# A change to a kernel

A Trainium2 kernel in Tile. Each change is traced through the code before it is run; then its result is given, and at the end why.

## The inputs

From the reference program:

~~~python
D_MODEL = 2048
BATCH = 1
SEQ = 256
DEPTH = 2
HEAD_DIM = 64
MIX_WIDTH = D_MODEL
A_WIDTH = MIX_WIDTH // 2
A_HEADS = A_WIDTH // HEAD_DIM
A_KV_HEADS = A_HEADS // 4
WINDOW = 128
B_WIDTH = MIX_WIDTH - A_WIDTH
POOL_WINDOWS = (2, 4, 8, 16)
POOL_GROUPS = len(POOL_WINDOWS)
POOL_GW = B_WIDTH // POOL_GROUPS
C_WIDTH = MIX_WIDTH // 2
C_HEADS = 4
C_DV = C_WIDTH // C_HEADS
C_DQK = C_DV // 2
C_CONV = 4
C_CHUNK = 64
FORGET_BIAS = 3.0
D_WIDTH = MIX_WIDTH - C_WIDTH
D_HEADS = D_WIDTH // HEAD_DIM
D_KV_HEADS = D_HEADS // 4
MOBA_BLOCK = 256
MOBA_TOPK = 3
MOBA_QCHUNK = 32
D_FF = 5632
FFN_CONV = 3
NORM_EPS = 1e-6
NEG_INF = -1e30
EVEN_IN = A_WIDTH + 2 * A_KV_HEADS * HEAD_DIM + B_WIDTH
ODD_IN = 2 * C_HEADS * C_DQK + 2 * C_WIDTH + 2 * C_HEADS + D_WIDTH + 2 * D_KV_HEADS * HEAD_DIM
N_EVEN = (DEPTH + 1) // 2
N_ODD = DEPTH // 2
kernel_name = 'hybrid_swa_pool_mlstm_moba_block'
_drawn_inputs = setup_inputs
def setup_inputs(seed: int = 0) -> dict:
    key = jax.random.key(seed)
    ks = jax.random.split(key, 25)
    D = D_MODEL
    def nrm(k, shape, s):
        return s * jax.random.normal(k, shape, jnp.float32)
    def gain(k, shape):
        return 1.0 + nrm(k, shape, 0.05)
    return {
        'x': nrm(ks[0], (BATCH, SEQ, D), 1.0),
        'c': nrm(ks[1], (BATCH, D), 1.0),
        'ada_w': nrm(ks[2], (DEPTH, D, 6 * D), D ** -0.5),
        'ada_b': nrm(ks[3], (DEPTH, 6 * D), 0.02),
        'norm_mix_pre': gain(ks[4], (DEPTH, D)),
        'norm_mix_post': gain(ks[5], (DEPTH, D)),
        'norm_ffn_pre': gain(ks[6], (DEPTH, D)),
        'norm_ffn_post': gain(ks[7], (DEPTH, D)),
        'ffn_w_up': nrm(ks[8], (DEPTH, D, 2 * D_FF), D ** -0.5),
        'ffn_conv_w': nrm(ks[9], (DEPTH, FFN_CONV, D_FF), FFN_CONV ** -0.5),
        'ffn_conv_b': nrm(ks[10], (DEPTH, D_FF), 0.02),
        'ffn_w_down': nrm(ks[11], (DEPTH, D_FF, D), D_FF ** -0.5),
        'ev_w_in': nrm(ks[12], (N_EVEN, D, EVEN_IN), D ** -0.5),
        'ev_w_out': nrm(ks[13], (N_EVEN, MIX_WIDTH, D), MIX_WIDTH ** -0.5),
        'ev_sinks': nrm(ks[14], (N_EVEN, A_HEADS), 1.0),
        'ev_pool_w': nrm(ks[15], (N_EVEN, POOL_GROUPS, POOL_GW, POOL_GW), POOL_GW ** -0.5),
        'ev_pool_b': nrm(ks[16], (N_EVEN, POOL_GROUPS, POOL_GW), 0.02),
        'ev_pool_scale': gain(ks[17], (N_EVEN, B_WIDTH)),
        'od_w_in': nrm(ks[18], (N_ODD, D, ODD_IN), D ** -0.5),
        'od_w_out': nrm(ks[19], (N_ODD, MIX_WIDTH, D), MIX_WIDTH ** -0.5),
        'od_conv_w': nrm(ks[20], (N_ODD, C_CONV, 2 * C_HEADS * C_DQK), C_CONV ** -0.5),
        'od_conv_b': nrm(ks[21], (N_ODD, 2 * C_HEADS * C_DQK), 0.02),
        'od_gate_b': jnp.concatenate([nrm(ks[22], (N_ODD, C_HEADS), 0.1),
                                      FORGET_BIAS + nrm(ks[23], (N_ODD, C_HEADS), 0.1)], axis=-1),
        'od_mh_norm': gain(ks[24], (N_ODD, C_WIDTH)),
    }
def setup_inputs(seed=0):
    import zlib
    import numpy as np
    out = dict(_drawn_inputs(seed))
    spreads = {}
    factors = {'ffn_conv_b': 6.084, 'ev_pool_b': 5.836, 'od_conv_b': 8.0, 'od_mh_norm': 13.896}
    for name, (base, spread) in spreads.items():
        noise = np.random.default_rng([zlib.crc32(name.encode()), seed]).standard_normal(out[name].shape)
        drawn = base * np.exp(spread * noise) if base else spread * noise
        out[name] = __import__('jax').numpy.asarray(drawn.astype(out[name].dtype))
    for name, factor in factors.items():
        out[name] = (out[name] * factor).astype(out[name].dtype)
    return out
~~~

## The kernel

This version passes the check below.

~~~python
from contextlib import ExitStack
import numpy as np
import concourse.bass as bass
import concourse.tile as tile
from concourse import mybir
from concourse._compat import with_exitstack
F32 = mybir.dt.float32
F32R = mybir.dt.float32r
AF = mybir.ActivationFunctionType
OP = mybir.AluOpType
AX = mybir.AxisListType
PSUM = bass.MemoryType.PSUM
D = 2048
T = 256
NK = D // 128
FF = 5632
NF = FF // 128
EPS = 1e-6
FAR = -2.6e32
FF_CHUNKS = ((0, 16), (16, 16), (32, 12))
N0 = 12
SH_M, SC_M, GT_M, SH_F, SC_F, GT_F = range(6)
DVE_ADA = ([(0, GT_M, b) for b in range(NK)] + [(0, s, b) for b in range(8, NK) for s in (SC_F, SH_F)]
           + [(0, GT_F, b) for b in range(NK)]
           + [(1, s, b) for s in (SC_M, SH_M, GT_M, SC_F, SH_F, GT_F) for b in range(NK)])
PAIRS = [(8 * t + j, 8 * t + 4 + j) for t in range(2) for j in range(4)]
HEADS = np.array([64 * h + e for pr in PAIRS for h in pr for e in range(64)])
def cols(v):
    return v.reshape(-1, 128).T
def w_tiles(w):
    k, m = w.shape
    return w.reshape(k // 128, 128, m // 128, 128).transpose(2, 1, 0, 3)
def w_halves(w):
    k, m = w.shape
    return w.reshape(2, 8, 128, m // 256, 256).transpose(3, 0, 2, 1, 4).reshape(-1, 128, 8, 256)
def w_quarters(w):
    k, m = w.shape
    w = w.reshape(4, 4, 128, m // 512, 4, 128).transpose(0, 3, 2, 4, 1, 5)
    return w.reshape(4, m // 512, 128, 16, 128)
def w_moving(w):
    k, m = w.shape
    return w.reshape(k // 512, 4, 128, m // 512, 512).transpose(3, 0, 2, 1, 4)
def ada_quarters(sc, sh):
    w = np.stack([sc.reshape(D, 4, 4, 4, 32), sh.reshape(D, 4, 4, 4, 32)], axis=4)
    w = w.transpose(1, 0, 3, 4, 2, 5).reshape(4, 8, 2, 128, 1024)
    return w.transpose(0, 1, 3, 2, 4)
class Smalls:
    def __init__(self):
        self.at, self.n = {}, 0
    def add(self, name, n):
        self.at[name] = (self.n, n)
        self.n += n
SM = Smalls()
for l in range(2):
    SM.add(f"ada_b{l}", 96)
    for nm in ("norm_mix_pre", "norm_mix_post", "norm_ffn_pre", "norm_ffn_post"):
        SM.add(f"{nm}{l}", NK)
    SM.add(f"ffn_w{l}", 3 * NF)
    SM.add(f"ffn_b{l}", NF)
SM.add("pool_b", 8)
SM.add("pool_scale", 8)
SM.add("sinks", 16)
SM.add("od_w", 32)
SM.add("od_b", 8)
SM.add("mh", 8)
SM.add("gate_b", 2)
def lay_out(i):
    f = lambda n: np.asarray(i[n])
    a = {}
    a["x"] = f("x")[0]
    c = f("c")[0]
    a["c_col"] = cols(c)
    a["c_row"] = c[None]
    aw = f("ada_w")
    sec = lambda l, s: aw[l][:, s * D:(s + 1) * D]
    a["ada_m"] = ada_quarters(sec(0, SC_M), sec(0, SH_M))
    a["ada_f"] = ada_quarters(sec(0, SC_F), sec(0, SH_F))
    a["ada_dve"] = np.stack([sec(l, s)[:, 128 * b:128 * b + 128].T for l, s, b in DVE_ADA])
    ev = f("ev_w_in")[0]
    a["ev_first"] = w_quarters(np.concatenate([ev[:, 1024:1280], ev[:, :1024][:, HEADS], ev[:, 1536:1792]], axis=1))
    a["ev_v"] = w_halves(ev[:, 1280:1536])
    a["ev_p"] = w_tiles(ev[:, 1792:])
    wo = f("ev_w_out")[0]
    a["ev_out"] = w_moving(np.concatenate([wo[:1024][HEADS], wo[1024:]]))
    a["pool_w"] = f("ev_pool_w")[0].reshape(4, 2, 128, 256).transpose(2, 0, 1, 3)
    od = f("od_w_in")[0]
    a["od_qk"] = w_tiles(od[:, :1024])
    a["od_v"] = w_halves(od[:, 1024:2048])
    a["od_o"] = w_tiles(od[:, 2048:3072])
    g = od[:, 3072:3080]
    z = np.zeros((D, 28), g.dtype)
    a["od_g"] = np.concatenate([g[:, :4], z, g[:, 4:]], axis=1).reshape(NK, 128, 36).transpose(1, 0, 2)
    a["od_q"] = w_tiles(od[:, 3080:4104][:, HEADS])
    a["od_k"] = w_tiles(od[:, 4104:4360])
    a["od_vd"] = w_halves(od[:, 4360:4616])
    wo = f("od_w_out")[0]
    a["od_out"] = w_moving(np.concatenate([wo[1024:][HEADS], wo[:1024]]))
    up, dn = f("ffn_w_up"), f("ffn_w_down")
    a["up"] = np.stack([w_tiles(up[l]) for l in range(2)])
    a["down"] = np.stack([w_moving(dn[l]) for l in range(2)])
    sm = np.zeros((128, SM.n), np.float32)
    def put(name, v):
        o, n = SM.at[name]
        sm[:, o:o + n] = v
    for l in range(2):
        put(f"ada_b{l}", cols(f("ada_b")[l]))
        for nm in ("norm_mix_pre", "norm_mix_post", "norm_ffn_pre", "norm_ffn_post"):
            put(f"{nm}{l}", cols(f(nm)[l]))
        put(f"ffn_w{l}", np.concatenate([cols(f("ffn_conv_w")[l][j]) for j in range(3)], axis=1))
        put(f"ffn_b{l}", cols(f("ffn_conv_b")[l]))
    put("pool_b", cols(f("ev_pool_b")[0].reshape(-1)))
    put("pool_scale", cols(f("ev_pool_scale")[0]))
    put("sinks", np.broadcast_to(f("ev_sinks")[0], (128, 16)))
    put("od_w", np.concatenate([cols(f("od_conv_w")[0][j]) for j in range(4)], axis=1))
    put("od_b", cols(f("od_conv_b")[0]))
    put("mh", cols(f("od_mh_norm")[0]))
    gb = np.zeros((128, 2), np.float32)
    gb[0:4, 0] = f("od_gate_b")[0][:4]
    gb[0:4, 1] = f("od_gate_b")[0][4:]
    put("gate_b", gb)
    a["smalls"] = sm
    return {k: np.ascontiguousarray(v) for k, v in a.items()}
@with_exitstack
def trunk(ctx: ExitStack, tc: tile.TileContext, A, out):
    nc = tc.nc
    const = ctx.enter_context(tc.tile_pool(name="const", bufs=1))
    wst = ctx.enter_context(tc.tile_pool(name="wst", bufs=4))
    whp = ctx.enter_context(tc.tile_pool(name="whp", bufs=6))
    wlp = ctx.enter_context(tc.tile_pool(name="wlp", bufs=5))
    gr = ctx.enter_context(tc.tile_pool(name="gr", bufs=41))
    sml = ctx.enter_context(tc.tile_pool(name="sml", bufs=4))
    pp = ctx.enter_context(tc.tile_pool(name="pp", bufs=8, space=PSUM))
    ALL = slice(None)
    def granule(dt=F32, shape=(128, 2, T)):
        return gr.tile(list(shape), dt, name="g", tag="g")
    def half(name, dt=F32):
        return sml.tile([128, T], dt, name=name, tag="t", bufs=4)
    def bank(shape):
        return pp.tile(list(shape), F32, name="ps", tag="ps")
    smalls = const.tile([128, SM.n], F32, name="smalls")
    c_col = const.tile([128, NK], F32, name="c_col")
    c_rep = const.tile([128, NK, 32], F32, name="c_rep")
    c_row = const.tile([128, D], F32, name="c_row")
    X = [const.tile([128, D], F32, name=f"x{t}") for t in range(2)]
    nc.sync.dma_start(c_col, A["c_col"])
    nc.scalar.activation(c_col, c_col, AF.Silu)
    nc.vector.tensor_copy(c_rep, c_col[:, :, None].to_broadcast([128, NK, 32]))
    def x_part(t, c):
        return X[t][:, 512 * c:512 * c + 512]
    def sm(name, j=None, n=1):
        o, w = SM.at[name]
        return smalls[:, o:o + w] if j is None else smalls[:, o + j:o + j + n]
    ones = const.tile([128, 128], F32, name="ones")
    nc.vector.memset(ones, 1.0)
    ones_r = const.tile([128, 128], F32R, name="ones_r")
    nc.vector.tensor_copy(ones_r, ones)
    ident = const.tile([128, 128], F32, name="ident")
    nc.gpsimd.affine_select(ident, ones, pattern=[[-1, 128]], compare_op=OP.is_equal, fill=0.0,
                            base=0, channel_multiplier=1)
    eps = const.tile([128, 1], F32, name="eps")
    nc.vector.memset(eps, EPS)
    dist = const.tile([128, 384], F32, name="dist")
    def distances(windowed):
        for q0, cs in ((0, slice(0, 128)), (128, slice(128, 384))):
            n = cs.stop - cs.start
            d = dist[:, cs]
            nc.gpsimd.iota(d, pattern=[[1, n]], base=-q0, channel_multiplier=-1, allow_small_or_imprecise_dtypes=True)
            nc.gpsimd.affine_select(d, d, pattern=[[-1, n]], compare_op=OP.is_ge, fill=FAR,
                                    base=q0, channel_multiplier=1)
            if windowed and q0:
                nc.gpsimd.affine_select(d, d, pattern=[[1, n]], compare_op=OP.is_gt, fill=FAR,
                                        base=128 - q0, channel_multiplier=-1)
        return dist
    after = const.tile([128, T], F32, name="after")
    nc.gpsimd.memset(after, 0.0)
    nc.gpsimd.affine_select(after, after, pattern=[[1, T]], compare_op=OP.is_ge, fill=-1e32,
                            base=0, channel_multiplier=-1)
    class Behind:
        gen, pace, due, fillers = iter(()), 0.0, 0.0, []
        def step(self):
            self.due += self.pace
            while self.due >= 1:
                self.due -= 1
                next(self.gen, None)
            for f in list(self.fillers):
                if next(f, 1) == 1:
                    self.fillers.remove(f)
        def fill(self, f):
            self.fillers.append(f)
            return f
        def drain(self, *fs):
            for f in fs:
                for _ in f:
                    pass
                if f in self.fillers:
                    self.fillers.remove(f)
        def finish(self):
            for _ in self.gen:
                pass
    behind = Behind()
    def load(src, shape=(128, NK, 128)):
        w = wst.tile(list(shape), F32, name="w", tag="w")
        nc.sync.dma_start(w, src)
        return w
    def split(src, hi, lo):
        nc.scalar.activation(hi, src, AF.Copy)
        nc.vector.tensor_tensor(lo, src, hi.bitcast(F32), op=OP.subtract)
    def load_split(src, shape=(128, NK, 128)):
        w = load(src, shape)
        n = shape[1]
        parts = []
        for i in range(2):
            a, b = (n // 2) * i, n if i else n // 2
            hi = whp.tile([128, b - a, shape[2]], F32R, name="whi", tag="whi")
            lo = wlp.tile([128, b - a, shape[2]], F32R, name="wlo", tag="wlo")
            split(w[:, a:b, :], hi, lo)
            parts.append((hi, lo))
        behind.step()
        def at(i):
            hi, lo = parts[i // (n // 2) if i < n else 1]
            i %= n // 2
            return hi[:, i, :], lo[:, i, :]
        return at
    def mm3(ps, lhs, rhs, first, last, **kw):
        (lh, ll), (rh, rl) = lhs, rhs
        nc.tensor.matmul(ps, lh, rh, start=first, stop=False, **kw)
        nc.tensor.matmul(ps, lh, rl, start=False, stop=False, **kw)
        nc.tensor.matmul(ps, ll, rh, start=False, stop=last, **kw)
    def products(srcs, act, nk=NK):
        W = [load_split(s, (128, nk, 128)) for s in srcs]
        PS = [bank((128, T)) for _ in srcs]
        for k in range(nk):
            for w, ps in zip(W, PS):
                mm3(ps, w(k), act(k), k == 0, k == nk - 1)
        return PS
    def product(src, act):
        return products([src], act)[0]
    def tok(a, t):
        return tuple(p[:, 128 * t:128 * t + 128] for p in a)
    def product_tok(srcs, act, dst):
        ps = [bank((128, 256)) for _ in range(2)]
        for h, src in enumerate(srcs):
            w = load_split(src, (128, 8, 256))
            for k in range(8):
                for t in range(2):
                    mm3(ps[t], tok(act(8 * h + k), t), w(k), h + k == 0, h == 1 and k == 7)
        for t in range(2):
            nc.scalar.activation(dst[:, t, :], ps[t], AF.Copy)
    mod = {(l, s): const.tile([128, NK], F32, name=f"mod{l}{s}") for l in range(2) for s in range(6)}
    ada_b = lambda l, s: sm(f"ada_b{l}", s * NK, NK)
    def ada_pair(name, q, sc, sh):
        ps = bank((128, 8, 32))
        for k2 in range(8):
            w = load(A[name][q, k2], (128, 2, 1024))
            for r in range(2):
                k = 2 * k2 + r
                for j in range(4):
                    nc.tensor.matmul(ps[32 * j:32 * j + 32], c_rep[:, k, :], w[:, r, 256 * j:256 * j + 256],
                                     start=k == 0, stop=k == NK - 1, tile_position=(0, 32 * j))
            if k2 < 7:
                yield
        tr = sml.tile([128, 8, 32], F32, name="tr", tag="t", bufs=4)
        nc.vector.transpose(tr.rearrange("p a b -> p (a b)"), ps.rearrange("p a b -> p (a b)"))
        c = slice(4 * q, 4 * q + 4)
        for s, a in ((sc, 0), (sh, 4)):
            nc.vector.tensor_tensor(mod[0, s][:, c], tr[:, a:a + 4, 0], ada_b(0, s)[:, c], op=OP.add)
        yield
    def ada_rows(n0, n1):
        for n in range(n0, n1):
            l, s, b = DVE_ADA[n]
            m = mod[l, s][:, b:b + 1]
            w = load(A["ada_dve"][n], (128, 1, D))[:, 0, :]
            nc.vector.scalar_tensor_tensor(w, w, 1.0, c_row, op0=OP.mult, op1=OP.mult, accum_out=m)
            nc.vector.tensor_tensor(m, m, ada_b(l, s)[:, b:b + 1], op=OP.add)
            yield
    def rstd2(ss):
        st = sml.tile([128, 2, 2], F32, name="r2", tag="r2", bufs=3)
        m, r = st[:, 0, :], st[:, 1, :]
        nc.vector.tensor_reduce(m, ss, axis=AX.X, op=OP.add)
        nc.scalar.activation(m, m, AF.Sqrt, bias=eps, scale=1.0 / D)
        nc.vector.reciprocal(r, m)
        return r
    def sums():
        return sml.tile([128, 2, 4], F32, name="ss", tag="ss", bufs=4)
    def square_sum(src, acc):
        nc.scalar.activation(granule(shape=(128, 512)), src, AF.Square, accum_out=acc)
    class Norm:
        def __init__(self, ss, l, sc, sh, gain):
            r = rstd2(ss)
            self.diag = []
            for t in range(2):
                d = sml.tile([128, 128], F32, name="diag", tag="diag", bufs=2)
                nc.vector.tensor_scalar(d, ident, r[:, t:t + 1], None, op0=OP.mult)
                self.diag.append(d)
            self.s = sml.tile([128, NK], F32, name="s", tag="s", bufs=2)
            self.sc, self.b, self.gain = mod[l, sc], mod[l, sh], sm(gain)
            self.H = {}
        def scale(self, c):
            nc.vector.scalar_tensor_tensor(self.s[:, c], self.sc[:, c], 1.0, self.gain[:, c], op0=OP.add, op1=OP.mult)
        def tile(self, k):
            if k not in self.H:
                ps = bank((128, T))
                for t in range(2):
                    nc.tensor.matmul(ps[:, 128 * t:128 * t + 128], X[t][:, 128 * k:128 * k + 128], self.diag[t],
                                     start=True, stop=True)
                h = half("h")
                nc.scalar.activation(h, ps, AF.Identity, scale=self.s[:, k:k + 1], bias=self.b[:, k:k + 1])
                g = granule(F32R)
                nc.vector.tensor_copy(g[:, 0, :], h)
                nc.vector.tensor_tensor(g[:, 1, :], h, g[:, 0, :].bitcast(F32), op=OP.subtract)
                self.H[k] = g[:, 0, :], g[:, 1, :]
            return self.H[k]
    def preload_sqrt(src):
        d = sml.tile([128, 1], F32, name="d", tag="d", bufs=1)
        nc.scalar.activation(d, src, AF.Sqrt)
    class Post:
        def __init__(self, l, gt, gain):
            self.l, self.gt, self.gain = l, gt, gain
            self.Y = {}
            self.ss = sums()
        def gates(self):
            a = sml.tile([128, NK], F32, name="a", tag="a", bufs=1)
            ar = sml.tile([128, 2, NK], F32R, name="ar", tag="ar", bufs=1)
            nc.vector.tensor_tensor(a, mod[self.l, self.gt], sm(self.gain), op=OP.mult)
            nc.vector.tensor_copy(ar[:, 0, :], a)
            nc.vector.tensor_tensor(ar[:, 1, :], a, ar[:, 0, :].bitcast(F32), op=OP.subtract)
            def diagonals(q):
                dg = []
                for e in range(2):
                    dg.append(granule(F32R, (128, 4, 128)))
                    nc.vector.tensor_tensor(dg[e], ident[:, None, :].to_broadcast([128, 4, 128]),
                                            ar[:, e, 4 * q:4 * q + 4].bitcast(F32)[:, :, None].to_broadcast([128, 4, 128]),
                                            op=OP.mult)
                return dg
            dg = diagonals(0)
            yield
            self.row = []
            for q in range(4):
                ps = bank((128, 512))
                for e in range(2):
                    nc.tensor.matmul(ps, ones_r, dg[e].rearrange("p a b -> p (a b)"), start=e == 0, stop=e == 1)
                if q < 3:
                    dg = diagonals(q + 1)
                self.row.append(granule(shape=(128, 512)))
                nc.scalar.activation(self.row[q], ps, AF.Copy)
                yield
        def take(self, c, PS, first, last):
            for t in range(2):
                ps = PS[t]
                if first:
                    self.Y[c, t] = granule(shape=(128, 512))
                y = self.Y[c, t]
                if first and last:
                    square_sum(ps, self.ss[:, t, c:c + 1])
                    nc.vector.tensor_tensor(y, ps, self.row[c], op=OP.mult)
                elif first:
                    nc.scalar.activation(y, ps, AF.Copy)
                else:
                    nc.vector.tensor_tensor(y, ps, y, op=OP.add)
                    if last:
                        square_sum(y, self.ss[:, t, c:c + 1])
                        nc.vector.tensor_tensor(y, y, self.row[c], op=OP.mult)
        def finish(self, each):
            r = rstd2(self.ss)
            for c in range(4):
                for t in range(2):
                    x = x_part(t, c)
                    nc.vector.scalar_tensor_tensor(x, self.Y[c, t], r[:, t:t + 1], x, op0=OP.mult, op1=OP.add)
                    each(t, c, x)
        def finish_norm(self, *norm):
            ss = sums()
            self.finish(lambda t, c, x: square_sum(x, ss[:, t, c:c + 1]))
            n = Norm(ss, *norm)
            n.scale(ALL)
            return n.tile
    def product_rows(srcs, acts, post, c, first, last):
        if last and c == 0:
            post.filler = behind.fill(post.gates())
        ps = [bank((128, 512)) for _ in range(2)]
        n = len(acts)
        for q, src in enumerate(srcs):
            w = load_split(src, (128, 4, 512))
            for k in range(4):
                a = acts[4 * q + k]
                for t in range(2):
                    mm3(ps[t], tok(a, t), w(k), q + k == 0, 4 * q + k == n - 1)
        if last and c == 3:
            behind.drain(post.filler)
        post.take(c, ps, first, last)
        if last and c == 1:
            preload_sqrt(post.ss[:, 0, 0:1])
    def key_halves(PS):
        kz = []
        for ps in PS:
            g = granule()
            nc.gpsimd.memset(g, 0.0)
            for e in range(2):
                nc.scalar.activation(g[64 * e:64 * e + 64, e, :], ps[64 * e:64 * e + 64, :], AF.Copy)
                kz.append(g[:, e, :])
        return kz
    def scores(q, kz, mask, h, sink):
        ps = bank((128, 384))
        nc.tensor.matmul(ps[:, 0:128], q[:, 0:128], kz[:, 0:128], start=True, stop=True)
        nc.tensor.matmul(ps[:, 128:384], q[:, 128:256], kz, start=True, stop=True)
        p = sml.tile([128, 384], F32, name="p", tag="p", bufs=6)
        nc.vector.scalar_tensor_tensor(p, mask, 2.0 ** (-(h + 1) / 2), ps, op0=OP.mult, op1=OP.add)
        st = sml.tile([128, 8], F32, name="st", tag="st", bufs=4)
        nm, den, es, rc = (st[:, 2 * i:2 * i + 2] for i in range(4))
        seg = (slice(0, 128), slice(128, 384))
        for i in range(2):
            nc.vector.reduce_max(nm[:, i:i + 1], p[:, seg[i]], axis=AX.X)
        if sink is None:
            nc.vector.tensor_scalar(nm, nm, -1.0, None, op0=OP.mult)
        else:
            nc.vector.tensor_scalar(nm, nm, sink, -1.0, op0=OP.max, op1=OP.mult)
            nc.scalar.activation(es, nm, AF.Exp, bias=sink)
        for i in range(2):
            nc.scalar.activation(p[:, seg[i]], p[:, seg[i]], AF.Exp, bias=nm[:, i:i + 1],
                                 accum_out=den[:, i:i + 1])
        if sink is not None:
            nc.vector.tensor_tensor(den, den, es, op=OP.add)
        nc.vector.reciprocal(rc, den)
        for i in range(2):
            nc.vector.tensor_scalar(p[:, seg[i]], p[:, seg[i]], rc[:, i:i + 1], None, op0=OP.mult)
        return p
    def attention(Q, kz, v, mask, sinks, mix):
        P = None
        for t in range(len(PAIRS) + 1):
            while len(Q) <= min(t, len(PAIRS) - 1):
                yield
            PT = []
            if t:
                for p in P:
                    ps = bank((128, 384))
                    for i in range(3):
                        nc.tensor.transpose(ps[:, 128 * i:128 * i + 128], p[:, 128 * i:128 * i + 128], ident)
                    PT.append(sml.tile([128, 384], F32, name="pt", tag="p", bufs=6))
                    nc.scalar.activation(PT[-1], ps, AF.Copy)
            if t < len(PAIRS):
                P = [scores(Q[t], kz[h // 4], mask, h, None if sinks is None else sinks(h)) for h in PAIRS[t]]
            if t:
                po = bank((128, T))
                for e, h in enumerate(PAIRS[t - 1]):
                    o = po[64 * e:64 * e + 64]
                    vs = lambda i: v[:, i, 64 * (h // 4):64 * (h // 4) + 64]
                    nc.tensor.matmul(o, vs(0), PT[e][:, 0:256], start=True, stop=False, tile_position=(0, 64 * e))
                    nc.tensor.matmul(o[:, 128:256], vs(1), PT[e][:, 256:384], start=False, stop=True,
                                     tile_position=(0, 64 * e))
                split(po, *mix(t - 1))
            yield
    class Copies:
        def __init__(self):
            self.g, self.e = None, 1
        def new(self):
            self.e ^= 1
            if self.e == 0:
                self.g = granule()
            return self.g[:, self.e, :]
        def copy(self, ps, **kw):
            d = self.new()
            nc.scalar.activation(d, ps, AF.Copy, **kw)
            return d
    def new_mix():
        M = {}
        def mix(k):
            if k not in M:
                g = granule(F32R)
                M[k] = g[:, 0, :], g[:, 1, :]
            return M[k]
        return mix
    def tiles(name):
        a = A[name]
        return [a[i] for i in range(a.shape[0])]
    def project_out(name, mix, post):
        for c in range(4):
            product_rows([A[name][c, q] for q in range(4)], [mix(k) for k in range(NK)], post, c, True, True)
        return post
    def pool_consts():
        t = const.tile([128, 16], F32, name="pos")
        nc.gpsimd.iota(t, pattern=[[1, 16]], base=1, channel_multiplier=0, allow_small_or_imprecise_dtypes=True)
        r = const.tile([128, 4, 16], F32, name="rec")
        for g in range(4):
            nc.vector.tensor_scalar(r[:, g, :], t, float(2 << g), None, op0=OP.min)
        nc.vector.reciprocal(r, r)
        return r
    def pool_tile(g, ps, rec):
        pd = sml.tile([128, 16 + T], F32, name="pd", tag="p", bufs=6)
        nc.gpsimd.memset(pd[:, 0:16], 0.0)
        nc.scalar.activation(pd[:, 16:], ps, AF.Copy)
        s = pd
        for i in range(g + 1):
            n, lag = (2 << i) - 1, 1 << i
            z = sml.tile([128, 16 + T], F32, name="pz", tag="p", bufs=6)
            nc.gpsimd.tensor_tensor(z[:, n:], s[:, n:], s[:, n - lag:16 + T - lag], op=OP.add)
            s = z
        d = half("pdiff")
        nc.vector.scalar_tensor_tensor(d, s[:, 16:], 1.0 / (2 << g), pd[:, 16:], op0=OP.mult, op1=OP.subtract)
        nc.vector.tensor_tensor(d[:, 0:16], s[:, 16:32], rec[:, g, :], op=OP.mult)
        nc.vector.tensor_tensor(d[:, 0:16], d[:, 0:16], pd[:, 16:32], op=OP.subtract)
        return d
    def pool_group(g, ds, pw, mix):
        for m in range(2):
            ps = bank((128, T))
            for k in range(2):
                nc.tensor.matmul(ps, pw[:, g, k, 128 * m:128 * m + 128], ds[k], start=k == 0, stop=k == 1)
            j = 2 * g + m
            y = half("py")
            nc.vector.tensor_scalar(y, ps, sm("pool_b", j), sm("pool_scale", j), op0=OP.add, op1=OP.mult)
            split(y, *mix(8 + j))
    def even_layer():
        quarters = [ada_pair("ada_m", q, SC_M, SH_M) for q in range(4)]
        for _ in range(4):
            next(quarters[0])
        for t in range(2):
            for c in range(4):
                nc.sync.dma_start(x_part(t, c), A["x"][128 * t:128 * t + 128, 512 * c:512 * c + 512])
        nc.sync.dma_start(smalls, A["smalls"])
        ss = sums()
        for t in range(2):
            for c in range(4):
                square_sum(x_part(t, c), ss[:, t, c:c + 1])
        norm = Norm(ss, 0, SC_M, SH_M, "norm_mix_pre0")
        acc = [bank((128, 2, T)) for _ in range(N0 // 2)]
        PS = [acc[m // 2][:, m % 2, :] for m in range(N0)]
        for _ in quarters[0]:
            pass
        for q in range(4):
            norm.scale(slice(4 * q, 4 * q + 4))
            for k in range(4 * q, 4 * q + 4):
                norm.tile(k)
            W = [load_split(A["ev_first"][q, g]) for g in range(N0 // 4)]
            if q == 0:
                nc.sync.dma_start(c_row, A["c_row"].to_broadcast([128, D]))
                nc.scalar.activation(c_row, c_row, AF.Silu)
            for m in range(N0):
                for k in range(4):
                    mm3(PS[m], W[m // 4](4 * (m % 4) + k), norm.tile(4 * q + k),
                        q + k == 0 and m % 2 == 0, q == 3 and k == 3, skip_group_check=True)
                if q < 3 and m in (7, 9):
                    next(quarters[q + 1])
            if q < 3:
                for _ in quarters[q + 1]:
                    pass
        act = norm.tile
        kz = key_halves(PS[0:2])
        Q = Copies()
        Q = [Q.copy(ps, scale=0.125) for ps in PS[2:10]]
        behind.pace = 3.0
        v = granule()
        product_tok(tiles("ev_v"), act, v)
        rec = pool_consts()
        pw = load(A["pool_w"], (128, 4, 2, 256))
        mix = new_mix()
        att = behind.fill(attention(Q, kz, v, distances(True), lambda h: sm("sinks", h), mix))
        ds = [pool_tile(0, PS[10], rec), pool_tile(0, PS[11], rec)]
        next(att)
        pool_group(0, ds, pw, mix)
        src = tiles("ev_p")
        for g in range(1, 4):
            ds = []
            for e in range(2):
                ps = product(src[2 * g - 2 + e], act)
                ds.append(pool_tile(g, ps, rec))
            pool_group(g, ds, pw, mix)
        post = Post(0, GT_M, "norm_mix_post0")
        behind.drain(att)
        return project_out("ev_out", mix, post)
    def gate_rows(act):
        w = load_split(A["od_g"], (128, NK, 36))
        ps = bank((128, T))
        for k in range(NK):
            mm3(ps[0:36, :], w(k), act(k), k == 0, k == NK - 1)
        raw = granule(shape=(128, T))
        nc.gpsimd.memset(raw, 0.0)
        nc.scalar.activation(raw[0:36, :], ps[0:36, :], AF.Copy)
        return raw
    def gates(raw, res):
        pf = bank((128, T))
        nc.tensor.matmul(pf[0:4, :], ident[:, 32:36], raw, start=True, stop=True)
        fi = granule()
        f, i = fi[0:4, 0, :], fi[0:4, 1, :]
        gb = sm("gate_b")
        nc.vector.tensor_scalar(f, pf[0:4, :], gb[0:4, 1:2], None, op0=OP.add)
        nc.vector.tensor_scalar(i, raw[0:4, :], gb[0:4, 0:1], None, op0=OP.add)
        ea = granule()
        e, lf = ea[0:4, 0, :], ea[0:4, 1, :]
        nc.scalar.activation(e, f, AF.Abs)
        nc.scalar.activation(e, e, AF.Exp, scale=-1.0)
        nc.scalar.activation(e, e, AF.Ln, bias=1.0)
        nc.vector.scalar_tensor_tensor(lf, f, 0.0, e, op0=OP.min, op1=OP.subtract)
        bm = granule()
        zero, b = bm[0:4, 0, :], bm[0:4, 1, :]
        nc.vector.memset(zero, 0.0)
        nc.vector.tensor_tensor_scan(b, lf, zero, 0.0, op0=OP.add, op1=OP.add)
        gm = granule()
        nc.gpsimd.memset(gm, 0.0)
        ib = granule(shape=(128, T))
        nc.gpsimd.memset(ib, 0.0)
        nc.vector.tensor_tensor(ib[0:4, :], i, b, op=OP.subtract)
        nc.vector.tensor_tensor_scan(gm[0:4, 0, :], ib[0:4, :], zero, 0.0, op0=OP.max, op1=OP.max)
        nc.vector.tensor_tensor(gm[0:4, 1, :], b, gm[0:4, 0, :], op=OP.add)
        yield
        yield
        pc = bank((128, 2, 4))
        for t in range(2):
            nc.tensor.matmul(pc[:, t, :], ib[:, 128 * t:128 * t + 128], ident[:, 0:4], start=True, stop=True)
        ibc = sml.tile([128, 2, 4], F32, name="ibc", tag="ibc", bufs=1)
        nc.vector.tensor_copy(ibc, pc)
        res += [gm, ibc]
    def mlstm(QK, V, gates, done):
        W, FL, NUM, SUM = {}, {}, {}, {}
        keep = Copies()
        while len(gates) < 2:
            yield
        gm, ibc = gates
        def weights(h):
            q, k = QK[h], QK[4 + h]
            sel = sml.tile([128, 128], F32, name="sel", tag="t", bufs=4)
            nc.vector.tensor_scalar(sel, ones, ident[:, h:h + 1], None, op0=OP.mult)
            pg = bank((128, 2, T))
            nc.tensor.matmul(pg, sel, gm, start=True, stop=True)
            w = sml.tile([128, 384], F32, name="wd", tag="p", bufs=6)
            nc.vector.scalar_tensor_tensor(w[:, 0:256], pg[:, 0, :], -1.0, after, op0=OP.mult, op1=OP.add)
            nc.vector.scalar_tensor_tensor(w[:, 256:384], pg[:, 0, 128:256], -1.0, after[:, 0:128],
                                           op0=OP.mult, op1=OP.add)
            nc.scalar.activation(w[:, 0:256], w[:, 0:256], AF.Exp, bias=ibc[:, 0, h:h + 1])
            nc.scalar.activation(w[:, 256:384], w[:, 256:384], AF.Exp, bias=ibc[:, 1, h:h + 1])
            FL[h] = half("fl")
            nc.scalar.activation(FL[h], pg[:, 1, :], AF.Exp, scale=-1.0)
            ps = bank((128, 384))
            nc.tensor.matmul(ps[:, 0:256], k[:, 0:128], q, start=True, stop=True)
            nc.tensor.matmul(ps[:, 256:384], k[:, 128:256], q[:, 128:256], start=True, stop=True)
            nc.vector.scalar_tensor_tensor(w, ps, 128.0 ** -0.5, w, op0=OP.mult, op1=OP.mult)
            W[h] = w
        def values(h):
            w, fl = W[h], FL[h]
            pd = bank((128, T))
            nc.tensor.matmul(pd, ones, w[:, 0:256], start=True, stop=False)
            nc.tensor.matmul(pd[:, 128:256], ones, w[:, 256:384], start=False, stop=True)
            den = half("den")
            nc.scalar.activation(den, pd, AF.Abs)
            nc.vector.tensor_tensor(fl, den, fl, op=OP.max)
            nc.vector.reciprocal(fl, fl)
            NUM[h] = granule()
            SUM[h] = granule()
            for m in range(2):
                pn = bank((128, T))
                vs = lambda t: V[h][:, t, 128 * m:128 * m + 128]
                nc.tensor.matmul(pn, vs(0), w[:, 0:256], start=True, stop=False)
                nc.tensor.matmul(pn[:, 128:256], vs(1), w[:, 256:384], start=False, stop=True)
                nc.vector.tensor_tensor(NUM[h][:, m, :], pn, fl, op=OP.mult)
                nc.scalar.activation(SUM[h][:, m, :], NUM[h][:, m, :], AF.Square)
        def squares(h):
            pr = bank((128, T))
            for m in range(2):
                nc.tensor.matmul(pr, ones, SUM[h][:, m, :], start=m == 0, stop=m == 1)
            SUM[h] = keep.copy(pr)
        for i in range(6):
            while len(V) < min(i, 4):
                yield
            if i < 4:
                weights(i)
            if 0 < i < 5:
                values(i - 1)
            if i > 1:
                squares(i - 2)
            yield
        for h in range(4):
            ms = SUM[h]
            nc.scalar.activation(ms, ms, AF.Sqrt, bias=eps, scale=1.0 / 256)
            nc.vector.reciprocal(ms, ms)
            nc.vector.tensor_tensor(NUM[h], NUM[h], ms[:, None, :].to_broadcast([128, 2, T]), op=OP.mult)
            done.append(NUM[h])
            if h % 2:
                yield
    def odd_layer(act):
        kz = key_halves(products(tiles("od_k"), act))
        v = granule()
        product_tok(tiles("od_vd"), act, v)
        Q = []
        qc = Copies()
        mix = new_mix()
        att = behind.fill(attention(Q, kz, v, distances(False), None, mix))
        for src in tiles("od_q"):
            Q.append(qc.copy(product(src, act), scale=0.125))
        G = []
        gate = behind.fill(gates(gate_rows(act), G))
        keep = Copies()
        QK = []
        for t, src in enumerate(tiles("od_qk")):
            ps = product(src, act)
            z = keep.new()
            cw = lambda j: sm("od_w", 8 * j + t)
            nc.scalar.activation(z, ps, AF.Identity, scale=cw(3), bias=sm("od_b", t))
            for lag in (1, 2, 3):
                nc.vector.scalar_tensor_tensor(z[:, lag:], ps[:, :T - lag], cw(3 - lag), z[:, lag:],
                                               op0=OP.mult, op1=OP.add)
            QK.append(z)
        behind.drain(gate)
        for z in QK:
            nc.scalar.activation(z, z, AF.Silu)
        src = tiles("od_v")
        C, V = [], []
        mem = behind.fill(mlstm(QK, V, G, C))
        for h in range(4):
            v = granule()
            product_tok(src[2 * h:2 * h + 2], act, v)
            V.append(v)
        behind.drain(att)
        O = Copies()
        os = []
        post = Post(1, GT_M, "norm_mix_post1")
        def finish(t):
            c, o = C[t // 2][:, t % 2, :], os[t]
            nc.vector.scalar_tensor_tensor(c, c, sm("mh", t), o, op0=OP.mult, op1=OP.mult)
            split(c, *mix(8 + t))
        n = 0
        for t, src in enumerate(tiles("od_o")):
            ps = product(src, act)
            os.append(O.new())
            nc.scalar.activation(os[t], ps, AF.Sigmoid)
            while n < t and n // 2 < len(C):
                finish(n)
                n += 1
        behind.drain(mem)
        for t in range(n, 8):
            finish(t)
        return project_out("od_out", mix, post)
    def ffn(l, act):
        post = Post(l, GT_F, f"norm_ffn_post{l}")
        up = A["up"][l]
        dn = A["down"][l]
        cw = lambda j, t: sm(f"ffn_w{l}", NF * j + t)
        for ci, (f0, n) in enumerate(FF_CHUNKS):
            hid = []
            for f in range(f0, f0 + n):
                if f == 0:
                    pg, pu = products([up[NF + f], up[f]], act)
                else:
                    pg = product(up[NF + f], act)
                    pu = product(up[f], act)
                z = half("z")
                nc.scalar.activation(z, pg, AF.Identity, scale=cw(2, f), bias=sm(f"ffn_b{l}", f))
                for lag in (1, 2):
                    nc.vector.scalar_tensor_tensor(z[:, lag:], pg[:, :T - lag], cw(2 - lag, f), z[:, lag:],
                                                   op0=OP.mult, op1=OP.add)
                nc.scalar.activation(z, z, AF.Gelu_apprx_tanh)
                nc.vector.tensor_tensor(z, pu, z, op=OP.mult)
                g = granule(F32R)
                hid.append((g[:, 0, :], g[:, 1, :]))
                split(z, *hid[-1])
            last = ci == len(FF_CHUNKS) - 1
            for c in range(4):
                product_rows([dn[c, f0 // 4 + q] for q in range(n // 4)], hid, post, c, ci == 0, last)
        return post
    def turns(*gens):
        gens = list(gens)
        while gens:
            for g in list(gens):
                if next(g, 1) == 1:
                    gens.remove(g)
                else:
                    yield
    def chain(*gens):
        for g in gens:
            yield from g
    behind.gen = chain(ada_rows(0, NK), turns(ada_rows(NK, 2 * NK), chain(*(ada_pair("ada_f", q, SC_F, SH_F) for q in range(2)))))
    post = even_layer()
    behind.finish()
    behind.gen = ada_rows(2 * NK, len(DVE_ADA))
    for l in range(2):
        if l:
            act = post.finish_norm(1, SC_M, SH_M, "norm_mix_pre1")
            behind.pace = 0.6
            post = odd_layer(act)
        act = post.finish_norm(l, SC_F, SH_F, f"norm_ffn_pre{l}")
        behind.pace = 0.6
        post = ffn(l, act)
    post.finish(lambda t, c, x: nc.sync.dma_start(out[128 * t:128 * t + 128, 512 * c:512 * c + 512], x))
def kernel(**inputs):
    import concourse.bacc as _bacc
    from concourse.bass_utils import run_bass_kernel_spmd as _run
    nc = _bacc.Bacc("TRN2", target_bir_lowering=False, num_devices=1)
    arrays, aps = {}, {}
    for name, a in lay_out(inputs).items():
        arrays[f"in_{name}_dram"] = a
        aps[name] = nc.dram_tensor(f"in_{name}_dram", a.shape, mybir.dt.from_np(a.dtype), kind="ExternalInput").ap()
    out = nc.dram_tensor("out_0_dram", (T, D), F32, kind="ExternalOutput").ap()
    with tile.TileContext(nc) as tc:
        trunk(tc, aps, out)
    r = _run(nc, [arrays], core_ids=[0])
    return np.asarray(r.results[0]["out_0_dram"])[None]
~~~

## The check

Each version is built for the chip and then run in the instruction-level simulator with its race detector on. The run must end, and the outputs must be finite and agree with the reference within bounds. A version can fail by a data race, a semaphore race, a deadlock, NaN or inf, wrong values, a read of memory that it has not written, or a refusal by the build. The simulator fills memory that was never written with NaN and refuses most reads of bytes that still belong to an earlier tile. Tile gives a tile its slot at its first write; tiles of one tag take their slots in the order in which the code first writes them, while other ready work may be reordered; a deadlock over slots is found when the kernel is built.

## Change 1, to the kernel above

~~~diff
--- before.py
+++ after.py
@@ -764,7 +764,8 @@
     def chain(*gens):
         for g in gens:
             yield from g
-    behind.gen = chain(ada_rows(0, NK), turns(ada_rows(NK, 2 * NK), chain(*(ada_pair("ada_f", q, SC_F, SH_F) for q in range(2)))))
+    behind.gen = chain(turns(ada_rows(0, NK), chain(*(ada_pair("ada_f", q, SC_F, SH_F) for q in range(2)))),
+                       ada_rows(NK, 2 * NK))
     post = even_layer()
     behind.finish()
     behind.gen = ada_rows(2 * NK, len(DVE_ADA))
~~~

### Trace

1. The single hunk rewrites `behind.gen`. Before: `ada_rows(0, NK)` alone, then `turns` of `ada_rows(NK, 2 * NK)` with two `ada_f` quarters. After: `turns(ada_rows(0, NK), two ada_f quarters)`, then `ada_rows(NK, 2 * NK)`. Touched: the program order of writes to `mod[0, GT_M]`, `mod[0, SC_F]` and `mod[0, SH_F]`, `"w"` loads, one `"ps"` bank per quarter, and one `"t"` tile per quarter.

2. What rows 0 to 15 write. `DVE_ADA` begins with `(0, GT_M, b) for b in range(NK)`, so row n writes column n of `mod[0, GT_M]` through `accum_out=m`, then adds the bias. Rows 16 to 31 are SC_F and SH_F for blocks 8 to 15. The quarters `ada_f` q = 0, 1 write columns 0 to 7 of SC_F and SH_F. Together these still cover every column, with no overlap.

3. How `turns` advances. One `next` on it resumes one member and then yields, since a member's `next(g, 1)` gives None, not 1. The order is therefore row 0, quarter, row 1, quarter, and so on. A quarter yields seven times for `k2 < 7` and once at its end, so two quarters supply 16 turns. Neither member runs out before the 32nd `next`. Row n is emitted at `next` number 2n + 1; row 15 comes at number 31.

4. Are the new early quarters safe in space and input? `c_rep` is written at the kernel's start, and `smalls` is loaded before `pace` becomes nonzero. The first quarter's bank opens at `next` 2, during the first `ev_v` load. `key_halves` and the `Q` copies have by then emitted the reads of acc[0..4]; acc[5] remains for `PS[10]` and `PS[11]`. With two `product_tok` banks and one quarter bank, that makes four of eight, before attention begins. The `tr` tile arrives at `next` 16, in the sixth load, and is read immediately. No slot cycle shows here.

5. Are SC_F and SH_F complete for the ffn norm? `post = even_layer()` is followed by `behind.finish()`, which runs the whole remaining chain before `post.finish_norm(l, SC_F, SH_F, ...)`. That line closes it for these two sections.

6. Is GT_M complete for its reader? The reader is in `Post.gates`: `nc.vector.tensor_tensor(a, mod[self.l, self.gt], sm(self.gain), op=OP.mult)`, over all 16 columns. It belongs to a filler created in `product_rows` when `last and c == 0`, inside `project_out`, before `behind.finish()`. The count of `next` calls up to it decides.

7. Counting. `pace` is 0.0 through the `ev_first` loads, so `due` stays 0. After `behind.pace = 3.0`, each `load_split` gives three. `ev_v` holds 2048 x 256 in `w_halves`: two tiles, 6 calls. `pw = load(...)` does not step. `ev_p` is 2560 - 1792 = 768 columns, six tiles, one `product` each: 18 calls, total 24. `behind.drain(att)` does not touch `gen`.

8. First load of `project_out`, c = 0, q = 0: the filler is already registered. `step` runs its `while self.due >= 1` loop first, giving calls 25, 26 and 27, then the fillers. `gates()` is started right there, after 27 calls. Its body has no wait or yield before the read.

9. Odd calls 1 to 27 are 14 of them, so rows 0 to 13 are emitted. Rows 14 and 15 come at calls 29 and 31, in the next load's step and after the read. Under the old order all 16 rows were done by call 16, which is the margin that has gone.

10. Can Tile's reordering repair this? The tile `mod[0, GT_M]` already has its slot from row 0. Dependencies follow the traced order, so the later writes of columns 14 and 15 are write-after-read against the multiply and must follow it. No other line writes those columns: `ada_pair` covers only SC and SH. The read takes bytes nothing has written, on every schedule.

11. Consequence downstream: columns 14 and 15 of `a` are NaN fill. `diagonals(3)` multiplies `ident` by them, and NaN times zero stays NaN, so the matmul with `ones_r` spreads it through `row[3]` and on to X. That is a result of the unwritten read, not a separate fault.

12. Weighing: the build should find no slot cycle, and Tile orders the accesses, so no race appears. The certain fault is the multiply in `Post.gates` reading two never-written columns; NaN follows from it. The forecast is an unwritten read, with non-finite values as the next likeliest label.

Verdict before the run: it reads memory that it has not written, or goes out of bounds (chance of passing: 3 in 100).

### Result

The version read memory that it had not written, or went out of bounds.

~~~text
RuntimeError: Attempt to read data for sbuf tensor mod02_101 (id: 20) accessed memory that's partially uninitialized
~~~

## Trying a fix

Steps 6 to 10 found this fault: `mod02_101` begins with the name built for `mod[0, GT_M]`, since `GT_M` is 2, and its unwritten part is columns 14 and 15. Row 15 must fall by call 27; eight rows ahead of the turns bring it to call 23.

~~~diff
--- before.py
+++ after.py
@@ -765,5 +765,6 @@
         for g in gens:
             yield from g
-    behind.gen = chain(turns(ada_rows(0, NK), chain(*(ada_pair("ada_f", q, SC_F, SH_F) for q in range(2)))),
+    behind.gen = chain(ada_rows(0, NK // 2),
+                       turns(ada_rows(NK // 2, NK), chain(*(ada_pair("ada_f", q, SC_F, SH_F) for q in range(2)))),
                        ada_rows(NK, 2 * NK))
     post = even_layer()
~~~

Rows 0 to 7 take calls 1 to 8 and rows 8 to 15 the odd calls 9 to 23, four calls before the gate read's step ends. The quarters still precede rows 16 to 31: their banks open at calls 10 and 25, one at a time. The first `tr` comes at call 24 beside one live `pdiff`, two of four slots. All 48 calls fit before the ffn norm. An unforeseen slot cycle is the small remaining risk. Chance of passing: 94 in 100.

The patched version passed the check.

The pass confirms that rows 14 and 15 now come before the gates' read, and that the moved quarters bring no slot deadlock; the patched version was not run on a chip. The patch cures the order by placing the writes of those columns before the read in the program, so that Tile makes the multiply wait for them. It gives up part of the interleaving: the first quarter opens at call 10, not 2, and the second runs alone over calls 25 to 32. A `behind.finish()` before `project_out` would also close it, with more order than needed.

## Why change 1 failed

A read depends only on writes traced before it, so Tile keeps the later writes of two columns behind the multiply instead of ahead of it. That rule comes from program order in the code. Before the change, rows 0 to 15 took calls 1 to 16 and were complete in the sixth load. On a chip the gates of those columns would be built from whatever bytes SBUF held (not run).

The trace in hindsight. Steps 7 to 9 decided it, and the recount of calls agrees. One detail of step 9 is false: the next load's step makes calls 28 to 30, so only row 14 (call 29) falls in it, and row 15 (call 31) falls in the step of the load after that. Both still come after the read, so the verdict is unchanged.

The failing run raised no slot deadlock ahead of the read, which step 4 had left as no cycle seen. The NaN spread of step 11 was not reached; the patched version writes both columns before the read and passes.

To carry over. When background generators are interleaved and paced by a call count, count the calls made by the first consumer's start and compare that with the call that emits the last column it reads.
